# A change to a kernel

A Trainium2 kernel in raw Bass. Each change is traced through the code before it is run; then its result is given, and at the end why.

## The inputs

From the reference program:

~~~python
D_MODEL = 1024
BATCH = 1
SEQ = 256
DEPTH = 1
HEAD_DIM = 128
DSA_HEADS = 4
MOBA_HEADS = 4
IDX_HEADS = 8
IDX_DIM = 64
DSA_TOPK_MAX = 256
MOBA_BLOCK = 256
MOBA_TOPK = 3
D_FF = -(-8 * D_MODEL // 768) * 256
ROPE_THETA = 10000.0
EPS = 1e-6
NEG = -1e30
DSA_Q_BLOCK = 128
MOBA_Q_BLOCK = 32
DSA_W = DSA_HEADS * HEAD_DIM
MOBA_W = MOBA_HEADS * HEAD_DIM
IN_SIZES = (DSA_W, DSA_W, DSA_W, IDX_HEADS * IDX_DIM, IDX_DIM, IDX_HEADS,
            MOBA_W, MOBA_W, MOBA_W, D_MODEL, D_MODEL)
IN_W = sum(IN_SIZES)
N_MOD = 6
DEPTH_2 = 2
N_A_LAYERS = DEPTH_2 // 2
N_B_LAYERS = DEPTH_2 - N_A_LAYERS
D_FF_2 = 2816
CONV_WIDTH = 3
N_HEADS = 16
HEAD_DIM_2 = D_MODEL // N_HEADS
N_KV_GROUPS = 4
HEADS_PER_GROUP = N_HEADS // N_KV_GROUPS
CMP_BLOCK = 32
CMP_STRIDE = 16
CMP_HIDDEN = 4 * HEAD_DIM_2
SEL_BLOCK = 64
N_SELECT = 16
WINDOW = 512
N_BRANCH = 3
N_KV_SLOTS = 6
QUERY_CHUNK = 32
FORCE_SCORE = 1e9
MASK_SCORE = -1e30
_drawn_inputs = setup_inputs
def setup_inputs(seed=0):
    out = dict(first_inputs(seed))
    for name, value in second_inputs(seed + 1).items():
        if name != "x":
            out[name + "_2"] = value
    return out
def setup_inputs(seed=0):
    import zlib
    import numpy as np
    out = dict(_drawn_inputs(seed))
    spreads = {}
    factors = {'g_mix_norm': 3.996,
     'g_ffn_norm': 2.802,
     'g_q_dsa': 8.0,
     'g_k_dsa': 8.0,
     'g_q_moba': 8.0,
     'g_k_moba': 8.0,
     'ffn_norm_2': 4.331,
     'kv_norm_2': 8.0,
     'cmp_pos_2': 3.219,
     'cmp_b1_2': 61.434,
     'k_norm_2': 8.0,
     'q_norm_2': 8.0}
    for name, (base, spread) in spreads.items():
        noise = np.random.default_rng([zlib.crc32(name.encode()), seed]).standard_normal(out[name].shape)
        drawn = base * np.exp(spread * noise) if base else spread * noise
        out[name] = __import__('jax').numpy.asarray(drawn.astype(out[name].dtype))
    for name, factor in factors.items():
        out[name] = (out[name] * factor).astype(out[name].dtype)
    return out
~~~

## The kernel

This version passes the check below. Parts that the changes do not touch are left out, as marked.

~~~python
from contextlib import ExitStack
import numpy as np
import concourse.bass as bass
from concourse import mybir
ALU = mybir.AluOpType
ACT = mybir.ActivationFunctionType
F32 = mybir.dt.float32
F32R = mybir.dt.float32r
BF16 = mybir.dt.bfloat16
AX = mybir.AxisListType
P = 128
T = 256
TT = T // P
D = 1024
KT = D // P
FF = 2816
GC = 256
NJ = FF // GC
UNIT = 2048
# ... lines 20 to 26 stand in the diff
LATE_BUFFER = (0, 1, 0, 1, 2, 3)
FIRST_PAIR = (2, 1, 2, 1, 2)
HD = 128
NH = 4
# ... lines 31 to 37 left out
TAKEN = -3e38
HI_SCALE = (IH ** -0.5) * (ID ** -0.5)
C_ID, C_SEL, C_COSH, C_SINH = 0, 128, 256, 512
C_COSI, C_SINI, C_MASK, C_CM, C_CV, C_END = 768, 896, 1024, 1280, 1312, 1344
# ... lines 42 to 48 stand in the diff
        cos, sin = np.cos(ang).astype(np.float32), np.sin(ang).astype(np.float32)
        for tt in range(TT):
            rows = slice(tt * P, (tt + 1) * P)
            t[:, at_cos + tt * dim:at_cos + (tt + 1) * dim] = np.concatenate([cos[rows], cos[rows]], 1)
# ... lines 53 to 69 left out
def make_plan():
    plan, units = [], []
    def add(kind, **a):
        item = dict(a, kind=kind)
        plan.append(item)
        return item
    def lin(stage, chunk, parts, before_evac=()):
        for part in range(parts):
# ... lines 78 to 81 left out
    def tgroup(stage, n, **a):
        return [dict(a, kind="tp", stage=stage, g=g) for g in range(n)]
    def ffn(f, stage, norm, then=None):
# ... lines 85 to 97 left out
    def begin_glu(stage, norm, pair=0, inside=None, frees=None):
# ... lines 99 to 103 left out
    def lin_out(stage, then, inside=()):
        part(stage, 0, 0, 2, inside=inside)
# ... lines 106 to 109 left out
        by_token_tile(stage, 1, 1, 2, between=tgroup("norm", 2, norm=then))
    def nsa_attention():
# ... lines 112 to 141 left out
        early = one("then split", unit=len(units) + 2 - RING)
# ... lines 143 to 167 left out
    def by_token_tile(stage, chunk, number, parts, between=(), behind=(), last=False):
# ... lines 169 to 178 left out
    def part(stage, chunk, number, parts, after=(), inside=(), held=False, pieces=False):
        subs = len(inside) if inside else 1
        for q in range(subs):
            add("lin", stage=stage, chunk=chunk, part=number, parts=parts, unit=len(units), sub=q, subs=subs)
            if inside:
                plan.extend(inside[q])
            if pieces:
                add("then piece", unit=len(units) - 1, q=q)
        units.append((stage, chunk, number))
        for a in after:
            plan.extend(a)
        if not held:
            add("then split", unit=len(units) - 1)
    def kvt(c, n):
        return [dict(kind="tp", stage="kvt", g=g, c=c) for g in range(n)]
    def evac(stage, chunk=0):
        return [dict(kind="evac", stage=stage, chunk=chunk)]
    def hold(times, at):
        return [dict(kind="hold", times=times, at=at)]
    def mod(m, half):
        return [dict(kind="mod", m=m, half=half)]
    def mod_load(m):
# ... lines 201 to 206 stand in the diff
        return [dict(kind="tp", stage="mrow2", g=m)]
    def mod_sum(m):
        return [dict(kind="tp", stage="mod", g=m)]
    def topk(tt, piece):
        return [dict(kind="topk", tt=tt, piece=piece)]
    def spread(steps, parts):
        n = 4 * parts
        quarters = [sum(steps[k * len(steps) // n:(k + 1) * len(steps) // n], []) for k in range(n)]
        return [quarters[4 * p_:4 * p_ + 4] for p_ in range(parts)]
    index = [[dict(kind="ix", tt=tt, pair=pr)] for tt in range(TT) for pr in range(4)]
# ... lines 217 to 219 left out
    xt, xh = ([dict(kind=kind, g=g) for g in range(4)] for kind in ("xt", "xh"))
    mod_a = [dict(kind="mod_a", norm=0, half=half) for half in range(2)]
    plan.extend(mod_load(2) + mod_load(0))
    plan.extend(mod_rows(2) + xt[:2] + mod_sum(2) + xt[2:] + mod_rows(0) + mod_sum(0) + mod_a[:1])
    add("then split", unit=-RING)
    plan.extend(xh[:2] + mod_load(3) + mod_load(1) + mod_rows(3))
# ... lines 226 to 247 stand in the diff
    part("va", 0, 1, 2, [tgroup("ka", 2), evac("va")], held=True)
    steps = attention([dict(b="dsa", h=h, tt=tt) for h in range(NH) for tt in range(TT)])
    inside = spread(steps, 3)
    part("gb", 0, 0, 2, [], inside[0], held=True, pieces=True)
    part("gb", 0, 1, 2, [evac("gb")], inside[1], held=True, pieces=True)
    part("gb", 1, 0, 2, [tgroup("o", 4)[:2]], inside[2], pieces=True)
    part("gb", 1, 1, 2, [evac("gb", 1), tgroup("o", 4)[2:]])
    add("sigmoid")
    part("bb", 0, 0, 1, [mod_load(9)])
    part("ba", 0, 0, 1, [evac("bb", 0)])
    part("bb", 1, 0, 1, [mod_row2(9), evac("ba", 0), mod_sum(9), evac("bb", 1), tgroup("merged", 4)[:2]])
    add("mod_a", norm=1, half=0)
    by_token_tile("ba", 1, 0, 1, behind=mod_load(10))
    part("out1", 0, 0, 2, [mod_load(11)], [tgroup("merged", 4)[2:], []])
    part("out1", 0, 1, 2, [evac("out1", 0)])
# ... lines 263 to 266 left out
    plan.extend(mod_row2(10) + mod_row2(11) + mod_sum(10) + mod_sum(11))
    plan.extend(tgroup("normf", 4, norm=1)[:2] + hold(3, 4))
    begin_glu("f0", 1, FIRST_PAIR[0], tgroup("normf", 4, norm=1)[2:])
# ... lines 270 to 279 left out
        for half in range(2):
# ... lines 281 to 319 left out
    for item in plan:
# ... lines 321 to 340 left out
    def number(key, n=1):
        count[key] = count.get(key, 0) + n
        return count[key] - n
    raw, issue = {}, []
# ... lines 345 to 352 left out
        raw[r] = entry
# ... lines 354 to 356 left out
    for item in full:
# ... lines 358 to 373 left out
        if k == "lin" and item.get("by_tt") and item["sub"] == 0:
            item["half"] = number("half")
        if k == "evac":
            st = item["stage"]
            if item.get("tt") == 0:
                item["half"] = count["half"] - 1
            if st not in ("out1", "co", "wo") and item.get("tt") != 0:
                pair_after[item["pi"]] = number(f"pair{pair_no(item['pi'])}") + 1
            if st in ("qi", "qb", "kb", "qa", "ka"):
                item["rope"] = number("rope")
            if st in ("qb", "kb", "qa", "ka", "qg") or (st == "kv" and item["chunk"]):
                item["nq"] = number("nq")
        if k == "cmp" and item["s"] == 0:
            item["nq"] = number("nq")
        if k == "tp":
            item["tg"] = number("tg")
            if item["stage"] == "mrow":
                item["of"] = number("mrow") // 2
            if item["stage"] == "mrow2":
                item["of"] = number("mrow", 2) // 2
            if item["stage"] in PAIRED:
                item["hl"] = number("hl")
            if item["stage"] != "p" and last_p is not None and item["tg"] - last_p[0] <= 2:
# ... lines 397 to 402 stand in the diff
            number("tg", len(item["keys"]))
            for u in range(item["have"], min(item["unit"] + 3 * NJ + RING, len(units))):
                unit_raw[u] = transfer("unit", u)
        if k == "xh":
            item["hl"] = number("hl")
        if k == "gp" and item["half"]:
            item["gi"] = number("gi")
        if k == "gt":
            item["tg"], item["gi"] = number("tg"), count["gi"] - 1
        if k in ("gu", "ffn", "nsa"):
            item["pairs_before"] = [count.get(f"pair{q}", 0) for q in range(2)]
        if k in ("qk", "sm", "pv") or (k == "tp" and item["stage"] == "p"):
            item["it"] = number("it " + k)
    find, made = {}, {}
    for item in full:
# ... lines 418 to 423 stand in the diff
            key = item["it"] if st == "p" else (item["c"], item["g"]) if "c" in item else item["g"]
            find["tg", st, key] = item["tg"]
            if st == "pn" and item["last"]:
                find["tg", "step", item["step"]] = item["tg"]
            if st in ("norm", "normf", "o", "merged", "cb"):
                made = dict(made, **{str(2 * item["g"] + q): ("tp", item["tg"]) for q in range(2)})
        if k == "xh":
            made = dict(made, **{str(2 * item["g"] + q): ("xh", item["g"]) for q in range(2)})
        if k == "evac" and (st == "qg" or (st == "kv" and item["chunk"])):
# ... lines 433 to 439 left out
            for a in item["keys"]:
                find["tg", "kvt", (a["c"], a["g"])] = a["tg"]
        if k == "mod":
# ... lines 443 to 449 stand in the diff
    return (r - EARLY) // RING + 1
PAIRED = ("norm", "normf", "o", "merged")
def two_block_program(nc, A, out):
    plan, units, raws, issue, unit_raw, find, pair_after, freed = make_plan()
# ... lines 454 to 458 left out
    in_at = dict(qa=0, ka=512, va=1024, qi=1536, ki=2048, qb=2120, kb=2632, vb=3144, ga=3656, gb=4680)
    plain = dict(ba=A["w_br_dsa"][0], bb=A["w_br_moba"][0], out1=A["w_out"][0], co=A["conv_w_out_2"][0],
                 kv=A["kv_w_2"], wo=A["nsa_w_o_2"][0])
    def unit_source(u):
        stage, c, part = units[u]
        ks = slice(4 * part, 4 * part + 4)
        if stage in in_at:
            if stage == "ki":
                return w_in[:, :, in_at["ki"]:in_at["ki"] + ID + IH], KT * (ID + IH)
            at = in_at[stage] + 512 * c
            return w_in[:, ks, at:at + 512], UNIT
        if stage in plain:
# ... lines 471 to 486 left out
    with ExitStack() as ctx:
# ... lines 488 to 490 left out
        def sem(name):
            if name not in sems:
                sems[name] = ctx.enter_context(nc.semaphore(name))
            return sems[name]
        raw = sb("raw_ring", [RING, UNIT])
# ... lines 496 to 506 left out
        const = sb("const", [C_END])
# ... lines 508 to 512 left out
        c_act = sb("c_act", [KT, 32])
# ... lines 514 to 519 left out
        half = sb("half", [16])
# ... lines 521 to 532 left out
        def carve(*shape):
            n = int(np.prod(shape))
            v = arena[:, used[0]:used[0] + n]
            used[0] += n
            assert used[0] <= arena_size, (used[0], arena_size)
            if len(shape) == 1:
                return v
            names = "abcd"[:len(shape)]
            return v.rearrange(f"p ({' '.join(names)}) -> p {' '.join(names)}",
                               **{k: s for k, s in zip(names[1:], shape[1:])})
# ... lines 543 to 559 left out
        acc = carve(2, 512)
# ... lines 561 to 563 left out
        score = carve(TT, T)
        kiw_t = pt_s[:, 0, :]
        mask_d = carve(TT, T)
# ... lines 567 to 572 stand in the diff
        hf = pq
        rows1, rows2 = glu_s[:, 0, 0:P], glu_s[:, 0, P:2 * P]
        rope_a, rope_b = glu_s[:, :, :].rearrange("p a b -> p (a b)"), glu_a[:, :, :].rearrange("p a b -> p (a b)")
        used[0] = base
        v_t = carve(KT, 2 + T)
        cv_t = carve(KT, T)
        y_t = carve(KT, T)
# ... lines 580 to 589 left out
        b1r = carve(2, 256)
# ... lines 591 to 617 left out
        sel = const[:, C_SEL:C_SEL + P]
# ... lines 619 to 623 left out
        def wait_group(eng, tg):
            eng.wait_ge(sem(f"t_free{tg % 2}"), tg // 2 + 1)
# ... lines 626 to 651 left out
        class Tick:
# ... lines 653 to 658 left out
            def wait(self, n=None):
                self.eng.wait_ge(self.sem, self.count if n is None else n)
            def step(self, ins):
                self(ins)
                self.wait()
# ... lines 664 to 667 left out
        def _(sp):
            def fill(slot, words, src):
                v, full = raw[:, slot, 0:words], sem(f"raw_full{slot}")
# ... lines 671 to 676 left out
            sp.dma_start(const[:, 0:C_COSH], A["const"][:, 0:C_COSH]).then_inc(sem("const_full"), 16)
# ... lines 678 to 686 left out
            while at < len(issue):
                r = issue[at]
                if r in loops:
# ... lines 690 to 692 left out
                    with sp.Fori(0, turns) as i:
                        for h in range(2):
                            for q in range(3):
                                rr = r + 3 * h + q
                                sp.wait_ge(sem("raw_done"), raws[rr - RING][1] + 1 + i * 6)
# ... lines 698 to 706 left out
                if r <= -LATE_AT:
# ... lines 708 to 711 left out
                    elif late < 4:
                        sp.wait_ge(sem("t_done"), find["tg", "mrow2", 9] + 1)
                    else:
                        sp.wait_ge(sem("t_done"), find["tg", "merged", 3] + 1)
# ... lines 716 to 718 left out
                if r < 0:
                    _, m, hf_ = raws[r]
                    side = -1 - r
                    name, value = freed[r + SIDE] if side >= SIDE else freed[2 + side]
                    sp.wait_ge(sem(name), value)
                    sp.dma_start(early[2 + side % SIDE], w_mod[:, 4 * hf_:4 * hf_ + 4, 512 * m:512 * m + 512])\
                      .then_inc(sem(f"side_full{side % SIDE}"), 16)
                    continue
                if r < EARLY:
                    _, m, hf_ = raws[r]
                    sp.dma_start(early[r], w_mod[:, 4 * hf_:4 * hf_ + 4, 512 * m:512 * m + 512]).then_inc(sem(f"early_full{r}"), 16)
# ... lines 730 to 744 left out
        def _(pool):
            tick = Tick(pool, "pool_tick")
            def inverse_root(dst, src, width, scale, done):
                tick.step(pool.tensor_scalar(src, src, 1.0 / width, EPS, ALU.mult, ALU.add))
                n = dst.free_size() if callable(dst.free_size) else dst.free_size
                hv = half[0:dst.shape[0], 0:n]
# ... lines 751 to 753 left out
                if scale != 1.0:
                    tick.step(ins)
                    ins = pool.tensor_scalar(dst, dst, scale, None, ALU.mult)
                ins.then_inc(sem(done), 1)
# ... lines 758 to 763 stand in the diff
                if k == "evac" and item["stage"] in ("qb", "kb", "qa", "ka"):
                    pool.wait_ge(sem("qss_ready"), item["nq"] + 1)
                    if item["stage"][0] == "q":
                        dst = rq[:, 0 if item["stage"] == "qa" else 1, :, :]
# ... lines 768 to 770 left out
                if k == "evac" and item["stage"] == "kv" and item["chunk"]:
# ... lines 772 to 774 left out
                if k == "evac" and item["stage"] == "qg":
# ... lines 776 to 781 left out
                if k == "lin" and item["stage"] == "kv" and item["chunk"] == 0 and item["part"] == 0 and item["sub"] == 0:
# ... lines 783 to 786 left out
                    pool.dma_start(b1r[0:1], A["cmp_b1_2"].rearrange("(o s) n -> o s n", o=1)).then_inc(sem("small_full"), 16)
# ... lines 788 to 792 left out
        def _(act):
# ... lines 794 to 811 left out
            for item in plan:
                k = item["kind"]
                if k == "init":
                    act.wait_ge(sem("c_t_done"), 1)
                    act.activation(c_act[:, :, :], bank[5][:, 0:KT].unsqueeze(2).to_broadcast([P, KT, 32]), ACT.Silu)\
                       .then_inc(sem("c_ready"), 1)
# ... lines 818 to 855 left out
                if k == "xh" and g == 1:
                    for i, g in enumerate(("g_q_dsa", "g_k_dsa", "g_q_moba", "g_k_moba")):
                        act.dma_start(gains[:, i, :], A[g].to_broadcast([P, HD])).then_inc(sem("gains_full"), 16)
                    act.dma_start(const[:, C_COSH:], A["const"][:, C_COSH:]).then_inc(sem("tables_full"), 16)
                if k == "tp":
                    st, tg, g = item["stage"], item["tg"], item["g"]
                    b = bank[6 + tg % 2]
                    if st in PAIRED or st in ("qi", "qb", "kb", "qa", "ka", "ki", "kiu", "gnt", "kvt", "qn", "hc", "kc", "pc") or \
                            (st == "mrow" and item["c"] == 0) or st == "mrow2" or \
                            (st == "p" and item["it"] % 2 == 0) or (st == "pn" and item["c"] % 2 == 0):
                        act.wait_ge(sem("t_done"), tg + 1)
# ... lines 867 to 889 left out
                    elif st == "mrow2" or (st == "mrow" and item["c"] == 0):
                        if item["of"] >= 2:
                            act.wait_ge(sem("t_done"), find["sum of", item["of"] - 2] + 1)
                        act.activation(acc[:, item["of"] % 2, :], b[:, :], ACT.Copy).then_inc(free, 1)
# ... lines 894 to 942 left out
                if k == "evac":
# ... lines 944 to 946 left out
                    if st == "cb" and item.get("tt") == 0:
                        act.wait_ge(sem("half_done"), item["half"] + 1)
                    elif st not in ("ba", "bb", "out1", "co", "wo"):
                        wait_product(act, st, c)
                    if st in ("qi", "qb", "kb", "qa", "ka"):
# ... lines 952 to 955 left out
                        if st != "qi":
# ... lines 957 to 959 left out
                    elif st == "ki":
                        act.activation(kiw_t[0:72, :], b[0][0:72, 0:T], ACT.Copy).then_inc(free, 1)
                        act.dma_start(gt[:, 0, :], A["b_mod"][0:1, 2 * D:3 * D].to_broadcast([P, D])).then_inc(sem("gt_full0"), 16)
                    elif st in ("va", "vb"):
                        if st == "va":
                            act.wait_ge(sem("pv_done"), 8)
                        for tt in range(TT):
# ... lines 967 to 972 stand in the diff
                    elif st == "cb":
                        for tt in range(TT) if "tt" not in item else [item["tt"]]:
                            ins = act.activation(b_s[:, tt, 512 * c:512 * c + 512], b[tt][:, :], ACT.Copy, scale=rstd[:, tt:tt + 1])
# ... lines 976 to 997 left out
                    elif st == "qg":
                        act.wait_ge(sem("rstd_ready"), 8)
                        if c:
                            act.wait_ge(sem("qss_ready"), item["nq"])
                            act.wait_ge(sem("t_done"), find["tg", "qn", (0, 1)] + 1)
# ... lines 1003 to 1018 left out
                if k == "sm":
# ... lines 1020 to 1022 left out
                    if it >= 2:
                        act.wait_ge(sem("t_done"), find["tg", "p", it - 2] + 1)
# ... lines 1025 to 1038 left out
                if k == "nexp":
# ... lines 1040 to 1044 left out
                    if half_ == 0 and step >= 2:
                        act.wait_ge(sem("t_done"), find["tg", "step", step - 2] + 1)
# ... lines 1047 to 1072 left out
                if k == "gt":
                    act.wait_ge(sem("t_done"), item["tg"] + 1)
                    act.activation(v_t[:, 2 * item["j"]:2 * item["j"] + 2, 2:2 + T],
                                   bank[6 + item["tg"] % 2][:, :].rearrange("p (a t) -> p a t", a=2), ACT.Copy)\
                       .then_inc(sem(f"t_free{item['tg'] % 2}"), 1)
                if k == "ffn":
# ... lines 1079 to 1081 left out
                    def step(jb, i=None):
                        two = lambda a: 0 if i is None else a * 2 * i
                        def next_split(q):
                            u = item["unit"] + (2 + 3 * (jb - 1) if jb else 0) + q + RING
                            if u >= len(units) or u < item["have"]:
                                return
                            split_at(u)
                        def split_at(u):
                            act.wait_ge(sem(f"raw_full{unit_raw[u] % RING}"), 32 * turn(unit_raw[u]) + two(32))
                            act.wait_ge(sem("unit_used"), u - RING + 1 + two(3))
                            act.activation(w_hi[:, u % RING, :], raw[:, unit_raw[u] % RING, :], ACT.Copy)\
                               .then_inc(sem("hi_ready"), 1)
                        def key_copies(c):
                            for a in item["keys"] if jb == 2 else ():
                                if a["c"] == c:
                                    act.wait_ge(sem("t_done"), a["tg"] + 1)
                                    act.activation(kn_t[:, c - 1, 2 * a["g"]:2 * a["g"] + 2, :].rearrange("p a b -> p (a b)"),
                                                   bank[6 + a["tg"] % 2][:, :], ACT.Copy).then_inc(sem(f"t_free{a['tg'] % 2}"), 1)
                        qs = [0, 1, 2] if jb else [0, 1]
                        key_copies(1)
                        next_split(0)
                        act.wait_ge(sem("unit_used"), item["unit"] + 3 * jb + (1 if jb else 2) + two(3))
                        for tt in range(TT):
                            act.activation(glu_s[:, tt, :], glu_bank(f, jb, tt)[:, 0:GC], ACT.Silu,
                                           scale=rstd[:, tt:tt + 1] if f else 1.0).then_inc(sem("sg_ready"), 1)
                        key_copies(2)
                        for q in qs[1:] if jb < NJ - 1 else [1]:
                            next_split(q)
                        tg = act_group(item, jb)
                        act.wait_ge(sem("t_done"), tg + 1 + two(1))
                        act.activation(f_hi[:, jb % 2, :, :].rearrange("p a b -> p (a b)"), bank[6 + tg % 2][:, :],
                                       ACT.Copy).then_inc(sem("hi_t"), 1)
                        if jb == NJ - 1:
                            next_split(2)
# ... lines 1116 to 1131 left out
        def _(dve):
            tick = Tick(dve, "dve_tick")
            updates, after_norm, after_update = [0], [], []
            def lo_split(u, r, two=lambda a: 0):
                dve.wait_ge(sem("hi_ready"), u + 1 + two(3))
                words = unit_size(u)
                dve.tensor_tensor(w_lo[:, u % RING, 0:words], raw[:, r % RING, 0:words],
                                  w_hi[:, u % RING, 0:words].bitcast(F32), ALU.subtract).then_inc(sem("raw_done"), 1)
            def rope(dst, src, cos, sin, heads, w, done=None):
# ... lines 1141 to 1150 left out
                tick.step(ins) if done is None else ins.then_inc(sem(done), 1)
# ... lines 1152 to 1166 left out
            def keys(c):
                dve.wait_ge(sem("qr_ready"), find["nq", "kv", c] + 1)
                if c == 2:
                    dve.wait_ge(sem("t_done"), find["tg", "kvt", (0, 3)] + 1)
# ... lines 1171 to 1193 left out
            def wait_rows(item, st, c):
                if item.get("tt") == 0:
                    dve.wait_ge(sem("half_done"), item["half"] + 1)
                else:
                    wait_product(dve, st, c)
            for item in plan:
# ... lines 1200 to 1205 left out
                if k == "piece":
# ... lines 1207 to 1213 left out
                    ins.then_inc(sem("raw_done"), 1) if q == 3 else tick(ins)
# ... lines 1215 to 1219 left out
                if k == "mod_a":
                    n = item["norm"]
                    for g in range(6 * n, 6 * n + 4):
                        if n or g % 2 == item["half"]:
                            wait_group(dve, find["tg", "mod", g])
                    c = slice(0, 8) if n else slice(4 * item["half"], 4 * item["half"] + 4)
                    dve.scalar_tensor_tensor(mod_s[:, n, c], modc[:, n, 8:16][:, c], 1.0, cols1[:, 8 * n:8 * n + 8][:, c],
                                             ALU.add, ALU.mult).then_inc(sem("mod_ready"), 1)
# ... lines 1228 to 1239 left out
                if k == "tp":
# ... lines 1241 to 1243 left out
                    if st == "mrow" and item["c"]:
                        dve.wait_ge(sem("t_done"), tg + 1)
                        wait_group(dve, find["tg", "mrow", (0, g)])
                        a = acc[:, item["of"] % 2, :]
                        dve.tensor_tensor(a, b[:, :], a, ALU.add).then_inc(free, 1)
                    if st == "mod":
                        dve.wait_ge(sem("t_done"), tg + 1)
# ... lines 1251 to 1278 left out
                    if st == "cb":
                        c0 = 2 * g
                        dve.wait_ge(sem("t_done"), tg + 1)
# ... lines 1282 to 1287 left out
                    if st == "p" and item["it"] % 2:
                        n = P * (item["tt"] + 1)
                        dve.wait_ge(sem("t_done"), tg + 1)
                        dve.tensor_copy(pt_s[:, item["it"] % 2, 0:n], b[:, 0:n]).then_inc(free, 1)
                    if st == "pn" and item["c"] % 2:
                        dve.wait_ge(sem("t_done"), tg + 1)
# ... lines 1294 to 1305 left out
                if k == "kir":
                    wait_group(dve, find["tg", "kiu", 0])
# ... lines 1308 to 1314 left out
                if k == "evac":
# ... lines 1316 to 1334 left out
                    elif st in ("qb", "kb", "qa", "ka"):
# ... lines 1336 to 1346 left out
                        tick.wait()
# ... lines 1348 to 1356 left out
                        dve.wait_ge(sem("t_done"), find["tg", before, 1] + 1)
# ... lines 1358 to 1393 left out
                if k == "rot":
                    tt = item["tt"]
                    dve.wait_ge(sem("t_done"), find["tg", "qb", 1] + 1)
# ... lines 1397 to 1448 left out
                    dve.tensor_scalar(o1[:, tt, at:at + HD], bank[6 + find["tg", "p", it] % 2][:, T:T + HD], rc[:, it:it + 1], None, ALU.mult)\
                       .then_inc(sem("o_ready"), 1)
                if k == "nsa":
                    h8 = slice(8 * item["c"], 8 * item["c"] + 8)
                    dve.wait_ge(sem("qr_ready"), find["nq", "qg", item["c"]] + 1)
                    dve.tensor_scalar(rqp[:, :, h8], rqn[:, :, h8], -1.0, None, ALU.mult).then_inc(sem("rqp_ready"), 1)
                if k == "nmax":
# ... lines 1456 to 1462 left out
                    tick.wait()
                    r_ = rqn[:, qt, 4 * g + 2 * half_:4 * g + 2 * half_ + 2].unsqueeze(2).to_broadcast([P, 2, 2])
                    dve.tensor_tensor(mn[:, c:c + 4].rearrange("p (j b) -> p j b", j=2), m, r_, ALU.mult).then_inc(sem("nmax_ready"), 1)
                if k == "nscale":
# ... lines 1467 to 1477 left out
                    dve.tensor_tensor(pv, pv, rc[:, c:c + 4].unsqueeze(2).to_broadcast([P, 4, n]), ALU.mult).then_inc(sem("nscale_done"), 1)
# ... lines 1479 to 1498 left out
                if k == "cs2":
# ... lines 1500 to 1503 left out
                    if tt:
                        dve.wait_ge(sem("t_done"), find["tg", "pc", (0, 0)] + 1)
# ... lines 1506 to 1534 left out
                if k == "gp" and item["half"]:
# ... lines 1536 to 1538 left out
                    for tt in range(TT):
                        dve.wait_ge(sem("sg_ready"), 2 * gi + tt + 1)
                        dve.scalar_tensor_tensor(glu_a[:, tt, :], bank[2 * (j % 2) + tt][:, GC:2 * GC], rstd[:, tt:tt + 1],
                                                 glu_s[:, tt, :], ALU.mult, ALU.mult).then_inc(sem("act_ready"), 1)
                if k == "ffn":
                    f = item["f"]
                    def step(jb, i=None):
                        two = lambda a: 0 if i is None else a * 2 * i
                        def next_lo(q):
                            u = item["unit"] + (2 + 3 * (jb - 1) if jb else 0) + q + RING
                            if u >= len(units) or u < item["have"]:
                                return
                            lo_split(u, unit_raw[u], two)
                        next_lo(0)
                        for tt in range(TT):
                            dve.wait_ge(sem("sg_ready"), 2 * (item["gi"] + jb) + tt + 1 + two(2))
                            dve.scalar_tensor_tensor(glu_a[:, tt, :], glu_bank(f, jb, tt)[:, GC:2 * GC], rstd[:, tt:tt + 1] if f else 1.0,
                                                     glu_s[:, tt, :], ALU.mult, ALU.mult).then_inc(sem("act_ready"), 1)
                        for q in [1, 2] if 0 < jb < NJ - 1 else [1]:
                            next_lo(q)
                        tg = act_group(item, jb)
                        dve.wait_ge(sem("hi_t"), item["hl"] + jb + 1 + two(1))
                        dve.tensor_tensor(f_lo[:, jb % 2, :, :].rearrange("p a b -> p (a b)"), bank[6 + tg % 2][:, :],
                                          f_hi[:, jb % 2, :, :].rearrange("p a b -> p (a b)").bitcast(F32), ALU.subtract)\
                           .then_inc(sem(f"t_free{tg % 2}"), 1)
# ... lines 1564 to 1589 left out
        def _(pe):
# ... lines 1591 to 1598 left out
            def glu_unit(u, half_, need=None, two=lambda a: 0, kks=range(4), pair=0):
                pe.wait_ge(sem("raw_done"), u + 1 + two(3))
# ... lines 1601 to 1613 left out
            def glu_transposes(tg, gi, two=lambda a: 0, one=0):
# ... lines 1615 to 1621 left out
                ins.then_inc(sem("t_done"), 1)
            for item in plan:
                k = item["kind"]
                if k == "init":
                    pe.wait_ge(sem("const_full"), 16)
                    pe.wait_ge(sem("c_full"), 16 * 2)
                    pe.transpose(bank[5][:, 0:KT], rows2[0:KT, :], ident[0:KT, 0:KT]).then_inc(sem("c_t_done"), 1)
# ... lines 1629 to 1631 left out
                if k == "xt":
# ... lines 1633 to 1635 left out
                    if g == 2:
                        pe.wait_ge(sem("cols_ready"), 1)
                        pe.wait_ge(sem("c_ready"), 1)
# ... lines 1639 to 1643 left out
                if k == "warm":
                    pe.wait_ge(sem("xh_done"), 2)
                    for _ in range(item["times"]):
                        pe.matmul(bank[2][:, 0:256], ident, const[:, 0:256], start=True, stop=True)
                if k == "hold":
                    for _ in range(item["times"]):
                        pe.matmul(bank[item["at"]][:, 256:512], ident, const[:, 0:256], start=True, stop=True)
                if k == "lin":
                    st, c, part, u, pi = item["stage"], item["chunk"], item["part"], item["unit"], item["pi"]
                    sub, subs = item.get("sub", 0), item.get("subs", 1)
                    pe.wait_ge(sem("raw_done"), u + 1)
# ... lines 1655 to 1661 left out
                            pe.wait_ge(sem("kc_ready"), 1)
                            pe.wait_ge(sem("v_bd_ready"), 1)
                    if st == "cm":
# ... lines 1665 to 1671 stand in the diff
                            kt = 8 * part + kk
                            wv = [r_[:, u % RING, 256 * kk:256 * kk + 256] for r_ in (w_hi, w_lo)]
                            ins = three(b[0][0:60, 0:256], blocks[c][0][:, kt, :], blocks[c][1][:, kt, :], wv[0], wv[1], False, kt == 15)
# ... lines 1675 to 1677 left out
                    if st in ("ki", "gn"):
                        n = {"ki": 72, "gn": 48}[st]
                        for kt in range(KT):
# ... lines 1681 to 1683 left out
                            ins = three(b[0][0:n, 0:T], whi, wlo, h_hi[:, kt, :], h_lo[:, kt, :], kt == 0, kt == KT - 1)
# ... lines 1685 to 1707 left out
                if k == "tp":
# ... lines 1709 to 1713 left out
                    if st == "mrow":
                        pe.wait_ge(sem("c_ready"), 1)
                        hh = item["c"]
                        r = find["raw", g, hh]
                        if r < 0:
                            pe.wait_ge(sem(f"side_full{(-1 - r) % SIDE}"), 16 * ((-1 - r) // SIDE + 1))
# ... lines 1720 to 1723 left out
                        wv = early[r if r >= 0 else 2 + (-1 - r) % SIDE] if r < EARLY else raw[:, r % RING, :].rearrange("p (k n) -> p k n", k=4)
                        for kk in range(4):
                            ins = pe.matmul(b[32 * kk:32 * kk + 32, :], c_act[:, 4 * hh + kk, :], wv[:, kk, :], start=True, stop=True)
                    elif st == "mrow2":
                        for hh in range(2):
                            late = find["raw", g, hh]
                            pe.wait_ge(sem(f"late_full{-LATE_AT - late}"), 16)
                            wv = early[LATE_BUFFER[-LATE_AT - late]]
# ... lines 1732 to 1738 stand in the diff
                        else:
                            for q in range(4):
                                ins = pe.matmul(b[:, q:q + 1], a[:, q * P:(q + 1) * P], sel[:, 0:1], start=True, stop=True)
# ... lines 1742 to 1758 left out
                    elif st in ("qb", "kb", "qa", "ka", "qi"):
                        pe.wait_ge(sem("rope_done"), ("qi", "qb", "kb", "qa", "ka").index(st) + 1)
# ... lines 1761 to 1764 left out
                    elif st in ("kiu", "gnt"):
                        n, src, of = (72, kiw_t, "ki") if st == "kiu" else (48, gn_t, "gn")
                        wait_pair(pe, find["pi", of, 0])
# ... lines 1768 to 1813 left out
                    ins.then_inc(sem("t_done"), 1)
                if k == "ix":
# ... lines 1816 to 1818 left out
                    else:
                        wait_group(pe, find["tg", "ki", 0])
                        for g in range(2):
                            wait_group(pe, find["tg", "qi", g])
# ... lines 1823 to 1839 left out
                if k == "pv":
                    it, tt, h = item["it"], item["tt"], item["h"]
                    wait_group(pe, find["tg", "p", it])
                    if it in (0, 8):
                        wait_pair(pe, find["pi", "vb" if it == 0 else "va", 0])
# ... lines 1845 to 1929 left out
                if k == "ffn":
                    f = item["f"]
                    def key_transposes(c):
                        for a in item["keys"]:
                            if a["c"] == c:
# ... lines 1935 to 1941 left out
                                ins.then_inc(sem("t_done"), 1)
                    def step(jb, i=None):
                        two = lambda a: 0 if i is None else a * 2 * i
                        u = item["unit"] + (2 + 3 * (jb - 1) if jb else 0)
                        if jb == 0:
                            glu_unit(u + 1, 1, item["need"], pair=FIRST_PAIR[f]).then_inc(sem("unit_used"), 1)
                            return
                        glu_unit(u, 0, None, two).then_inc(sem("unit_used"), 1)
                        if jb == 1:
                            glu_transposes(act_group(item, 0), item["gi"])
                        if jb == 2:
                            key_transposes(1)
                        glu_unit(u + 1, 1, None, two).then_inc(sem("unit_used"), 1)
                        if jb == 2:
                            key_transposes(2)
                        u += 2
                        tg = act_group(item, jb - 1)
                        pe.wait_ge(sem("raw_done"), u + 1 + two(3))
                        pe.wait_ge(sem(f"t_free{tg % 2}"), tg // 2 + 1 + (0 if i is None else i))
                        fb = (jb - 1) % 2
                        for kk in range(2):
                            for tt in range(TT):
                                for nb in range(2):
                                    ins = down_product(u, fb, kk, nb, tt, jb == 1 and kk == 0, False)
                            if jb == NJ - 1 and kk == 0:
                                glu_transposes(act_group(item, jb), item["gi"] + jb)
                        ins.then_inc(sem("unit_used"), 1)
                        if jb < NJ - 1:
                            glu_transposes(act_group(item, jb), item["gi"] + jb, two, 0 if i is None else i)
# ... lines 1971 to 1979 left out
                if k == "dn":
# ... lines 1981 to 1983 left out
                    if q == 0:
                        pe.wait_ge(sem("raw_done"), u + 1)
# ... lines 1986 to 1993 left out
def kernel(**inputs):
# ... lines 1995 to 2000 left out
    for name in _INS:
        a = _np.ascontiguousarray(inputs[name])
        arrays[f"in_{name}_dram"] = a
        args[name] = nc.dram_tensor(f"in_{name}_dram", a.shape, _mybir.dt.from_np(a.dtype), kind="ExternalInput").ap()
    arrays["const_dram"] = constant_table()
    args["const"] = nc.dram_tensor("const_dram", (P, C_END), F32, kind="ExternalInput").ap()
# ... lines 2007 to 2010 left out
~~~

## The check

Each version is built for the chip and then run in the instruction-level simulator with its race detector on. The run must end, and the outputs must be finite and agree with the reference within bounds. A version can fail by a data race, a semaphore race, a deadlock, NaN or inf, wrong values, a read of memory that it has not written, or a refusal by the build. The simulator fills memory that was never written with NaN and refuses most reads of bytes that still belong to an earlier tile. The race detector takes semaphore waits and drains, with what follows from them, as order. Queue order serves between TensorE's matmuls and transposes, except in the row-tile case below; on another engine it does not order a compute instruction's write after an earlier compute instruction's read, whatever the distance. It also counts as data races, when nothing orders them, two engines on one PSUM bank and 32-partition quadrant, reads included; two matmuls from different row tiles of one tiling mode into one bank and quadrant; and two Pool instructions in which different Q7 cores both read or both write the same 16 partitions, the cores being counted from each operand's start partition. A wait on an engine's compute instruction covers its earlier compute instructions. Most reads of SBUF or PSUM bytes last written under another tensor's name are refused, padding included.

## Change 1, to the kernel above

~~~diff
--- before.py
+++ after.py
@@ -20,7 +20,7 @@
 RING = 3
 EARLY = 6
 EARLY_MODS = (2, 0, 3)
-SIDE_MODS = (4, 5, 6)
+SIDE_MODS = (4, 5, 6, 7)
 SIDE = 2
 LATE_MODS = (9, 10, 11)
 LATE_AT = 100
@@ -42,7 +42,7 @@
 def constant_table():
     t = np.zeros((P, C_END), np.float32)
     t[:, C_ID:C_ID + P] = np.eye(P, dtype=np.float32)
-    t[0:P:32, C_SEL:C_SEL + P] = 1.0
+    t[:, C_SEL:C_SEL + P] = 1.0 / 32
     for dim, at_cos, at_sin in ((HD, C_COSH, C_SINH), (ID, C_COSI, C_SINI)):
         inv = np.float32(10000.0) ** (-np.arange(0, dim, 2, dtype=np.float32) / np.float32(dim))
         ang = np.arange(T, dtype=np.float32)[:, None] * inv[None, :].astype(np.float32)
@@ -201,6 +201,8 @@
         return mod(m, 0) + mod(m, 1)
     def mod_row(m, half):
         return [dict(kind="tp", stage="mrow", g=m, c=half)]
+    def mod_pool(m, half):
+        return [dict(kind="pmod", m=m, half=half)]
     def mod_rows(m):
         return mod_row(m, 0) + mod_row(m, 1)
     def mod_row2(m):
@@ -226,22 +228,22 @@
     part("qi", 0, 0, 2, [mod_sum(1), [dict(kind="warm", times=10)], mod_a[1:], [dict(kind="then split", unit=1 - RING)], xh[2:]],
          [mod_sum(3) + mod_row(1, 0), mod_row(1, 1)])
     part("qi", 0, 1, 2, [evac("qi"), mod(4, 0)])
-    part("ki", 0, 0, 1, [mod_row(4, 0), evac("ki"), mod(4, 1)])
-    part("qb", 0, 0, 2, [mod_row(4, 1), [dict(kind="kir")], mod(5, 0)], [[dict(kind="tp", stage="kiu", g=0)], []])
-    part("qb", 0, 1, 2, [mod_sum(4), tgroup("qi", 2), tgroup("ki", 1), mod_row(5, 0), evac("qb"), mod(5, 1)])
-    part("kb", 0, 0, 2, [mod_row(5, 1), mod(6, 0)])
-    part("kb", 0, 1, 2, [mod_sum(5), tgroup("qb", 2), mod_row(6, 0), evac("kb"), mod(6, 1)], [index[0], [], index[1], index[2]])
+    part("ki", 0, 0, 1, [evac("ki"), mod_pool(4, 0), mod(4, 1)])
+    part("qb", 0, 0, 2, [mod_pool(4, 1), [dict(kind="kir")], mod(5, 0)], [[dict(kind="tp", stage="kiu", g=0)], []])
+    part("qb", 0, 1, 2, [mod_sum(4), tgroup("qi", 2), tgroup("ki", 1), evac("qb"), mod_pool(5, 0), mod(5, 1)])
+    part("kb", 0, 0, 2, [mod_pool(5, 1), mod(6, 0)])
+    part("kb", 0, 1, 2, [mod_sum(5), tgroup("qb", 2), evac("kb"), mod_pool(6, 0), mod(6, 1)], [index[0], [], index[1], index[2]])
     rot = [[dict(kind="rot", tt=tt)] for tt in range(TT)] + [[dict(kind="rot scale")]]
-    part("vb", 0, 0, 2, [mod_row(6, 1)], [[], index[3], index[4], index[5] + rot[0]])
-    part("vb", 0, 1, 2, [mod_sum(6), evac("vb")], [rot[1], index[6], index[7], rot[2]])
+    part("vb", 0, 0, 2, [mod_pool(6, 1), mod(7, 0)], [[], index[3], index[4], index[5] + rot[0]])
+    part("vb", 0, 1, 2, [mod_sum(6), evac("vb"), mod_pool(7, 0), mod(7, 1)], [rot[1], index[6], index[7], rot[2]])
     steps = attention([dict(b="moba", h=h, tt=tt) for h in range(NH) for tt in range(TT)])
     inside = spread(steps, 4)
-    part("ga", 0, 0, 2, [topk(0, 0)], [tgroup("kb", 2) + inside[0][0]] + inside[0][1:])
+    part("ga", 0, 0, 2, [topk(0, 0), mod_pool(7, 1)], [tgroup("kb", 2) + inside[0][0]] + inside[0][1:])
     part("ga", 0, 1, 2, [evac("ga"), topk(0, 1)], inside[1])
     part("ga", 1, 0, 2, [topk(0, 2)], inside[2])
-    part("ga", 1, 1, 2, [evac("ga", 1), topk(0, 3), mod(7, 0)], inside[3])
-    part("qa", 0, 0, 2, [mod_row(7, 0), mod(7, 1), topk(1, 0)])
-    part("qa", 0, 1, 2, [mod_row(7, 1), evac("qa"), mod(8, 0)])
+    part("ga", 1, 1, 2, [evac("ga", 1), topk(0, 3)], inside[3])
+    part("qa", 0, 0, 2, [topk(1, 0)])
+    part("qa", 0, 1, 2, [evac("qa"), mod(8, 0)])
     part("ka", 0, 0, 2, [mod_sum(7), mod_row(8, 0), mod(8, 1), topk(1, 1)])
     part("ka", 0, 1, 2, [tgroup("qa", 2), mod_row(8, 1), evac("ka")])
     part("va", 0, 0, 2, [mod_sum(8), topk(1, 2), topk(1, 3)])
@@ -397,6 +399,8 @@
                 item["outputs"] = last_p[1] + 1
             if item["stage"] == "p":
                 last_p = item["tg"], count.get("it tp", 0)
+        if k == "pmod":
+            item["of"], item["done"] = number("mrow") // 2, number("pmod")
         if k == "ffn":
             item["tg"], item["hl"], item["gi"] = number("tg", NJ), number("hl", NJ), number("gi", NJ)
             item["keys"] = [dict(c=c, g=g, tg=item["tg"] + 2 + 2 * (c - 1) + g) for c in (1, 2) for g in range(2)] if item["f"] == 3 else []
@@ -418,6 +422,9 @@
         k, st = item["kind"], item.get("stage")
         if k == "tp" and st in ("mrow", "mrow2"):
             find["of", item["g"]] = item["of"]
+        if k == "pmod":
+            find["of", item["m"]] = item["of"]
+            find["pool", item["m"], item["half"]] = item["done"] + 1
         if k == "tp" and st == "mod":
             find["sum of", find["of", item["g"]]] = item["tg"]
         if k == "tp":
@@ -443,7 +450,8 @@
             find["raw", item["m"], item["half"]] = item["raw"]
         if k in ("lin", "gu", "ffn", "gp"):
             item["need"] = made
-    freed = {r: ("raw_done", e[1] + 1) if e[0] == "unit" else ("t_done", find["tg", "mrow", (e[2], e[1])] + 1)
+    freed = {r: ("raw_done", e[1] + 1) if e[0] == "unit" else ("pool_half", find["pool", e[1], e[2]])
+             if e[1] in SIDE_MODS else ("t_done", find["tg", "mrow", (e[2], e[1])] + 1)
              for r, e in raw.items() if r > -LATE_AT}
     return full, units, raw, issue, unit_raw, find, pair_after, freed
 def turn(r):
@@ -567,6 +575,7 @@
         kiw = carve(TT, 72)
         kid = carve(TT, P)
         wi = carve(TT, IH)
+        c_32 = carve(KT)
         rl = carve(2, T)
         early = [v.rearrange("p (k n) -> p k n", k=4) for v in
                  (arena[:, at:at + UNIT] for at in early_at)]
@@ -758,6 +767,29 @@
             tick.step(pool.memset(half[:, :], -0.5))
             for item in plan:
                 k = item["kind"]
+                if k == "pmod":
+                    side = -1 - find["raw", item["m"], item["half"]]
+                    if item["done"] == 0:
+                        pool.wait_ge(sem("c_ready"), 1)
+                        tick.step(pool.tensor_scalar(c_32, c_act[:, :, 0], 32.0, None, ALU.mult))
+                    if item["half"] == 0:
+                        pool.wait_ge(sem("t_done"), find["sum of", item["of"] - 2] + 1)
+                    pool.wait_ge(sem(f"side_full{side % SIDE}"), 16 * (side // SIDE + 1))
+                    a = acc[:, item["of"] % 2, :]
+                    w = early[2 + side % SIDE]
+                    for kk in range(4):
+                        c = 4 * item["half"] + kk
+                        ins = pool.tensor_scalar(w[:, kk, :], w[:, kk, :], c_32[:, c:c + 1], None, ALU.mult)
+                        tick(ins)
+                    tick.wait()
+                    tick(pool.tensor_tensor(w[:, 0, :], w[:, 0, :], w[:, 1, :], ALU.add))
+                    tick.step(pool.tensor_tensor(w[:, 2, :], w[:, 2, :], w[:, 3, :], ALU.add))
+                    if item["half"] == 0:
+                        ins = pool.tensor_tensor(a, w[:, 0, :], w[:, 2, :], ALU.add)
+                    else:
+                        tick.step(pool.tensor_tensor(a, a, w[:, 0, :], ALU.add))
+                        ins = pool.tensor_tensor(a, a, w[:, 2, :], ALU.add)
+                    ins.then_inc(sem("pool_half"), 1)
                 if k == "square":
                     pool.wait_ge(sem("ss_ready"), item["n"] + 1)
                     inverse_root(rstd[:, :], ss[:, :], D, 1.0, "rstd_ready")
@@ -967,6 +999,7 @@
                             ins = act.activation(v_s[:, tt, :], b[tt][:, :], ACT.Copy)
                         ins.then_inc(free, 1)
                     elif st in ("ga", "gb"):
+                        act.wait_ge(sem("pool_half"), 2 * len(SIDE_MODS))
                         for tt in range(TT):
                             ins = act.activation(sig[:, tt, 0 if st == "ga" else 1, 512 * c:512 * c + 512], b[tt][:, :], ACT.Copy)
                         ins.then_inc(free, 1)
@@ -1665,7 +1698,7 @@
                         pe.wait_ge(sem("xp_ready"), c + 1)
                         if part == 0:
                             pe.wait_ge(sem("small_full"), 16 * 4)
-                            pe.matmul(b[0][0:60, 0:256], sel[0:1, 0:60], b1r[0:1, c, :], start=True, stop=False)
+                            pe.matmul(b[0][0:60, 0:256], const[0:1, C_COSH:C_COSH + 60], b1r[0:1, c, :], start=True, stop=False)
                         for kk in range(8):
                             if kk * subs // 8 != sub:
                                 continue
@@ -1732,7 +1765,10 @@
                             for kk in range(4):
                                 ins = pe.matmul(b[32 * kk:32 * kk + 32, :], c_act[:, 4 * hh + kk, :], wv[:, kk, :], start=hh == 0, stop=hh == 1)
                     elif st == "mod":
-                        wait_group(pe, find["tg", "mrow2", g] if g in LATE_MODS else find["tg", "mrow", (1, g)])
+                        if g in SIDE_MODS:
+                            pe.wait_ge(sem("pool_half"), find["pool", g, 1])
+                        else:
+                            wait_group(pe, find["tg", "mrow2", g] if g in LATE_MODS else find["tg", "mrow", (1, g)])
                         a = acc[:, find["of", g] % 2, :]
                         if g // 2 in (2, 5):
                             ins = pe.matmul(b[:, :], sel, a, start=True, stop=True)
~~~

### Trace

1. The hunks in order.
- `SIDE_MODS` gains 7, so m = 7 moves from the raw ring to side buffers `early[2]`, `early[3]`.
- The `sel` columns of `const` become 1/32 in all 128 rows.
- `mod_pool` adds plan kind `pmod`.
- The plan swaps `mod_row` for `mod_pool` for m = 4 to 7, and loads 7 earlier.
- `make_plan` numbers `of` and `done`, fills `find["of"]` and `find["pool"]`, and moves `freed` to `pool_half`.
- `c_32 = carve(KT)` adds 8 words.
- Pool gains the product code on `c_act`, `c_32`, `early[2..3]`, `acc`.
- ACT `ga`/`gb` evacuation waits `pool_half` for 8.
- The `cm` bias matmul takes its ones from `C_COSH`.
- The PE `mod` stage waits `pool_half` for side mods.

2. Do both kinds of rows sum correctly with 1/32? The TensorE rows are `b[32 * kk:32 * kk + 32, :]` from `c_act[:, 4 * hh + kk, :]`. `c_act` is broadcast over its 32 columns, so each group of 32 rows is identical. Formerly one row per group had weight 1; now 32 equal rows have weight 1/32. For Pool, row p of `acc` holds the sum over k of w[p,k,n]·32·c[p,k], and the sum over p times 1/32 gives the product. 1/32 and 32 are exact in fp32. Both forms of the `mod` matmul, `sel` as stationary and `sel[:, 0:1]` as moving, give the same factor.

3. Does another use of `sel` break? The `cm` bias used `sel[0:1, 0:60]`, which would now be 1/32. It now reads `const[0:1, C_COSH:C_COSH + 60]`: row 0, tile 0 of the cosine table, cos(0) = 1 for all 128 columns. These bytes arrive with the ACT DMA on `tables_full`; the rope instructions, whose results PE waits for, use the same tables, long before `cm`. The DVE wait on `tables_full` is among left-out lines.

4. Trace of `of`. Plan order 2, 0, 3, 1 gives 0, 1, 2, 3. Each m has two `pmod` items, each counting one `mrow`, so 4, 5, 6, 7 get 4, 5, 6, 7, and 8 gets 8. `acc` slots alternate 0, 1, 0, 1.
- m = 4, half 0: Pool waits for the sum of `of` 2 (m = 3), which itself waited for DVE's add into slot 0.
- m = 6: waits for the sum of m = 4.
- m = 7: waits for the sum of m = 5.
- m = 8: ACT waits `find["sum of", 6]`, and that PE sum waited `pool_half` 6, after Pool's last write of slot 0.
- m = 9 likewise waits for the sum of 7.
No slot is rewritten under a reader.

5. Pool's own order. The four in-place products touch disjoint `w[:, kk, :]`; `tick.wait()` follows. The adds into `w[:, 0, :]` and `w[:, 2, :]` are disjoint, and `tick.step` on the second waits for both. Half 0 then writes `a` without a tick. Is half 1's read of `a` ordered after it? Before it come four ticked products and `tick.wait()`, and a wait on a later Pool instruction covers the earlier one. The two adds into `a` in half 1 are parted by `tick.step`. `c_32` is stepped before its first use. All operands start at partition 0, so each core keeps its own partitions. Everything is in SBUF, and a `[P, 1]` fp32 scalar is an ordinary operand.

6. Side buffer turns. `done` runs 0 to 7 in the order (4,0), (4,1), … (7,1); sides run 0 to 7 alike. Side 0 uses `freed[2]`, an early mod 0 load, still `t_done`. Side 2, (5,0), uses `freed[-1]`: `pool_half` 1. Side 5, (6,1), uses `freed[-4]`, side 3: value 4. Side 7 uses `freed[-6]`, side 5: value 6. The conditional in `freed` parses as unit, else side mod, else `t_done`. The last increment comes from the final add, whose wait covers the in-place writes before it. Full waits are 16 · (side // 2 + 1), at most 64, with one DMA in flight per semaphore.

7. Could SP and Pool lock? Load (6,0) waits `pool_half` 3, set by (5,0), which now stands after Pool's `evac qb` wait on `qss_ready`. That needs `qb` part 1, whose unit stands before `mod(6, 0)` in the plan. Load (7,0) waits for (6,0), after `evac kb`; `kb` part 1 also precedes `mod(7, 0)`. PE sum 4 waits `pool_half` 2, from (4,1), before it in the plan. ACT at `evac ga` waits 8; `pmod(7, 1)` stands after `ga` part 0, and itself waits only for side load 7, the wait for sum 5 standing at `pmod(7, 0)`. Every edge points backward in plan order. The exact issue list is in left-out lines, but a load declared by its `mod` item has no cause to precede it.

8. Counts and banks. `pmod` takes no `tg`, so bank and `t_free` parity shift together through `item["tg"]` and `find`. Removed `mrow` groups take their `t_free` increments away with their numbers. Moving m = 7 out of the ring shifts raw numbers by 2; `turn(r)` and `unit_raw[u] % RING` follow. The `mod` wait on `("mrow", (1, g))` is gone for side mods, as is its key in `freed`, so no missing lookup remains.

9. Longer life of `early[2..3]`. They used to be read until `mod_row(6, 1)` after `vb` part 0; now Pool writes them until `pmod(7, 1)` after `ga` part 0. Which tenants start in that span? `v_s`, `k_t` and the softmax buffers do, and `sig` starts at `evac ga`. `sig` is indexed as 2 tiles × 2 × 1024 = 4096 words, exactly two units, and the new ACT wait `pool_half` 8 guards it. `early_at` is left out, so the other tenants cannot be excluded by address.

10. `c_32` moves `rl` by 32 bytes and Pool may write it as soon as `c_ready` holds and Pool is past the first `square`. Whether those 8 words lie under an early buffer or past the arena depends on `early_at` and `arena_size`, both left out. Within the carve it is apart from `wi` and `rl`, and its last read is `pmod(7, 1)`, before the next phase's `used[0] = base` tenants such as `v_t`.

11. Weighing. No printed line shows a fault. The riskiest new access is Pool's in-place write of `early[2..3]` during `ga`, closed toward `sig` by `act.wait_ge(sem("pool_half"), 2 * len(SIDE_MODS))`. What remains is an unseen overlay with a softmax buffer or `c_32`, which would be a race. The forecast is a pass.

Verdict before the run: it passes the check (chance of passing: 75 in 100).

### Result

The version passed the check. It also gave the right result on a Trainium2 chip.

## Why change 1 passed

A near version was refused by the build:

~~~text
ValueError: I-923: Engine Pool is invalid for TensorScalarPtr instruction. Must be DVE. A scalar_tensor_tensor runs only on the Vector engine (DVE), and the compiler refuses the program. Use nc.vector.scalar_tensor_tensor
  line 2037, in kernel: two_block_program(nc, args, out)
  line 753, in two_block_program: @block.gpsimd
  line 784, in _: ins = pool.scalar_tensor_tensor(a, w, c, a, ALU.mult, ALU.add)
~~~

From that version to this one:

~~~diff
--- before.py
+++ after.py
@@ -777,11 +777,18 @@
                     pool.wait_ge(sem(f"side_full{side % SIDE}"), 16 * (side // SIDE + 1))
                     a = acc[:, item["of"] % 2, :]
+                    w = early[2 + side % SIDE]
                     for kk in range(4):
-                        w, c = early[2 + side % SIDE][:, kk, :], c_32[:, 4 * item["half"] + kk:4 * item["half"] + kk + 1]
-                        if item["half"] == 0 and kk == 0:
-                            ins = pool.tensor_scalar(a, w, c, None, ALU.mult)
-                        else:
-                            ins = pool.scalar_tensor_tensor(a, w, c, a, ALU.mult, ALU.add)
-                        tick.step(ins) if kk < 3 else ins.then_inc(sem("pool_half"), 1)
+                        c = 4 * item["half"] + kk
+                        ins = pool.tensor_scalar(w[:, kk, :], w[:, kk, :], c_32[:, c:c + 1], None, ALU.mult)
+                        tick(ins)
+                    tick.wait()
+                    tick(pool.tensor_tensor(w[:, 0, :], w[:, 0, :], w[:, 1, :], ALU.add))
+                    tick.step(pool.tensor_tensor(w[:, 2, :], w[:, 2, :], w[:, 3, :], ALU.add))
+                    if item["half"] == 0:
+                        ins = pool.tensor_tensor(a, w[:, 0, :], w[:, 2, :], ALU.add)
+                    else:
+                        tick.step(pool.tensor_tensor(a, a, w[:, 0, :], ALU.add))
+                        ins = pool.tensor_tensor(a, a, w[:, 2, :], ALU.add)
+                    ins.then_inc(sem("pool_half"), 1)
                 if k == "square":
                     pool.wait_ge(sem("ss_ready"), item["n"] + 1)
~~~

The place that could most easily have broken is the new arithmetic on Pool. The near version accumulated each product with `pool.scalar_tensor_tensor(a, w, c, a, ALU.mult, ALU.add)`, and the build refused it: `scalar_tensor_tensor` runs only on the Vector engine. That rule comes from the message.

This version keeps Pool and splits the work. `pool.tensor_scalar(w[:, kk, :], w[:, kk, :], c_32[:, c:c + 1], None, ALU.mult)` multiplies in place, and `pool.tensor_tensor` adds. The build and the chip run accepted both forms.

The split makes the side buffer a written operand, with new dependences between Pool instructions. The GPSIMD page of the Trainium skill says that consecutive Pool instructions are no barrier between the Q7 cores and asks for a semaphore wait where a different core wrote the bytes. The race detector wants waits here too. `tick.wait()` closes the four products before the adds, and `tick.step` closes the adds that feed `a`. `pool_half` rises only on the last add, and `freed` makes the next side load into that buffer wait for it. With 4 side mods of 2 halves the count reaches 8, the value in `act.wait_ge(sem("pool_half"), 2 * len(SIDE_MODS))`. A version without those waits is not run.

The trace in hindsight. The forecast was right. Step 5 came nearest the deciding place: its account of `tick.wait()` and `tick.step` holds on recount. It checked memory and the `[P, 1]` scalar, but never asked whether each instruction form is allowed on Pool, which is what stopped the near version. Steps 4 and 6 recount correctly: `of` 4 to 7 for the side mods, buffer values 1, 4 and 6 for sides 2, 5 and 7, and 64 as the last full count. Steps 7, 9 and 10 rested partly on left-out lines: the issue list, `early_at` and `arena_size`. The pass shows no fault there in the simulator, with no race reported from the longer life of `early[2..3]` or from `c_32`, and the right result came from the chip run.

To carry over. When work moves to Pool, check first that each instruction form may run there, `scalar_tensor_tensor` being refused. Then check that the split forms have a wait at each new dependence and signal only after the last read of the buffer.
